# A change to a kernel

A Trainium2 kernel in Tile for eight cores. Each change is traced through the code before it is run; then its result is given, and at the end why.

## The inputs

From the reference program:

~~~python
D_MODEL = 1024
BATCH = 1
SEQ = 512
DEPTH = 1
N_META = 16
N_ATTN_HEADS = 16
QK_NOPE_DIM = 64
QK_ROPE_DIM = 32
QK_HEAD_DIM = QK_NOPE_DIM + QK_ROPE_DIM
V_HEAD_DIM = 64
Q_LORA_RANK = 384
KV_LORA_RANK = 256
ROPE_THETA = 10000.0
ATTN_WIDTH = N_ATTN_HEADS * V_HEAD_DIM
Q_BLOCK = 128
SSD_EXPAND = 2
SSD_WIDTH = SSD_EXPAND * D_MODEL
SSD_HEAD_DIM = 64
N_SSD_HEADS = SSD_WIDTH // SSD_HEAD_DIM
N_SSD_GROUPS = 4
D_STATE = 128
CONV_WIDTH = 5
CONV_DIM = SSD_WIDTH + 2 * N_SSD_GROUPS * D_STATE
CHUNK = 128
N_BRANCHES = 2
NORM_EPS = 1e-6
IN_SPLITS = (Q_LORA_RANK, KV_LORA_RANK, QK_ROPE_DIM, ATTN_WIDTH, SSD_WIDTH, CONV_DIM, 2 * N_SSD_HEADS, N_BRANCHES * D_MODEL)
IN_DIM = Q_LORA_RANK + KV_LORA_RANK + QK_ROPE_DIM + ATTN_WIDTH + SSD_WIDTH + CONV_DIM + 2 * N_SSD_HEADS + N_BRANCHES * D_MODEL
kernel_name = "hybrid_mla_ssd_meta_encoder"
_drawn_inputs = setup_float32
def setup_float32(seed: int = 0) -> dict:
    key = jax.random.key(0)
    ks = jax.random.split(key, 20)
    f32 = jnp.float32
    nrm = lambda k, shape, s: jax.random.normal(k, shape, f32) * s
    gain = lambda k, shape: 1.0 + 0.02 * jax.random.normal(k, shape, f32)
    u = jax.random.uniform(ks[10], (DEPTH, 2, N_SSD_HEADS), f32)
    dt0 = jnp.exp(u * (math.log(0.1) - math.log(0.001)) + math.log(0.001))
    dt_bias = dt0 + jnp.log(-jnp.expm1(-dt0))
    a_log = jnp.log(jax.random.uniform(ks[11], (DEPTH, 2, N_SSD_HEADS), f32, 1.0, 16.0))
    return {
        "x": jax.random.normal(ks[0], (BATCH, SEQ, D_MODEL), f32),
        "meta_tokens": nrm(ks[1], (N_META, D_MODEL), 1.0),
        "norm_w": gain(ks[2], (DEPTH, D_MODEL)),
        "w_in": nrm(ks[3], (DEPTH, D_MODEL, IN_DIM), D_MODEL ** -0.5),
        "q_norm_w": gain(ks[4], (DEPTH, Q_LORA_RANK)),
        "w_uq": nrm(ks[5], (DEPTH, Q_LORA_RANK, N_ATTN_HEADS * QK_HEAD_DIM), Q_LORA_RANK ** -0.5),
        "kv_norm_w": gain(ks[6], (DEPTH, KV_LORA_RANK)),
        "w_ukv": nrm(ks[7], (DEPTH, KV_LORA_RANK, N_ATTN_HEADS * (QK_NOPE_DIM + V_HEAD_DIM)), KV_LORA_RANK ** -0.5),
        "w_attn_proj": nrm(ks[8], (DEPTH, ATTN_WIDTH, D_MODEL), ATTN_WIDTH ** -0.5),
        "conv_w": nrm(ks[9], (DEPTH, CONV_WIDTH, CONV_DIM), CONV_WIDTH ** -0.5),
        "conv_b": nrm(ks[12], (DEPTH, CONV_DIM), 0.02),
        "dt_bias": dt_bias,
        "a_log": a_log,
        "d_skip": 1.0 + 0.1 * jax.random.normal(ks[13], (DEPTH, N_SSD_HEADS), f32),
        "ssd_norm_w": gain(ks[14], (DEPTH, SSD_WIDTH)),
        "w_ssd_proj": nrm(ks[15], (DEPTH, SSD_WIDTH, D_MODEL), SSD_WIDTH ** -0.5),
        "w_out": nrm(ks[16], (DEPTH, D_MODEL, D_MODEL), D_MODEL ** -0.5),
        "final_norm_w": gain(ks[17], (D_MODEL,)),
    }
def setup_float32(seed=0):
    import zlib
    import numpy as np
    out = dict(_drawn_inputs(seed))
    spreads = {}
    factors = {'meta_tokens': 3.518,
     'norm_w': 3.812,
     'q_norm_w': 8.0,
     'kv_norm_w': 8.0,
     'conv_b': 30.056,
     'ssd_norm_w': 46.888,
     'final_norm_w': 8.258,
     'd_skip': 8.0}
    for name, (base, spread) in spreads.items():
        noise = np.random.default_rng([zlib.crc32(name.encode()), seed]).standard_normal(out[name].shape)
        drawn = base * np.exp(spread * noise) if base else spread * noise
        out[name] = __import__('jax').numpy.asarray(drawn.astype(out[name].dtype))
    for name, factor in factors.items():
        out[name] = (out[name] * factor).astype(out[name].dtype)
    return out
def setup_inputs():
    return {k: jnp.asarray(v).astype(jnp.bfloat16) for k, v in setup_float32(0).items()}
~~~

## The kernel

This version passes the check below. Parts that the changes do not touch are left out, as marked.

~~~python
from contextlib import ExitStack
import numpy as np
import ml_dtypes
from concourse import mybir
import concourse.bass as bass
from concourse.libnrt import PhysicalAddress, get_dma_mask_from_physical, logical_to_physical_core_id
from concourse.kernels.custom_comms.operand import DstId, remote_transfer
BF = mybir.dt.bfloat16
F32 = mybir.dt.float32
AF = mybir.ActivationFunctionType
OP = mybir.AluOpType
AX = mybir.AxisListType
ALL = ("core_a", "core_b", "hbm")
GROUPS = [list(range(8))]
EPS = 1e-6
def input_shard_spec():
    return {
        "x": (None, ALL, None),
        "w_uq": (None, None, ALL),
        "w_ukv": (None, None, ALL),
        "a_log": (None, None, ALL),
        "d_skip": (None, ALL),
        "ssd_norm_w": (None, ALL),
    }
def _tables():
    i = np.arange(128)
    ident = np.eye(128)
# ... lines 28 to 43 left out
    sel = np.eye(64).reshape(64, 2, 32).astype(ml_dtypes.bfloat16)
    return sq, pair, ropeq, ropek, sel
def kernel(tc, ins, outs):
# ... lines 47 to 54 left out
    sel_d = nc.inline_tensor(sel_np, name="sel_table")
    wv = w_in.rearrange("(k p) c -> p k c", p=128)
    with tc.sbuf_pool(name="sb", bufs=1) as sb, tc.sbuf_pool(name="work", bufs=3) as wk, \
            tc.psum_pool(name="ps", bufs=8) as pp, tc.manual_schedule(), ExitStack() as stack:
        n = [0]
        def st(shape, dt=BF, name=None):
            n[0] += 1
            return sb.tile(shape, dt, name=name or f"t{n[0]}")
        def bank(name="bank"):
            return pp.tile([128, 512], F32, name=name, tag="bank")
        dma = nc.sync.dma_start
        V, S, P, T = nc.vector, nc.scalar, nc.gpsimd, nc.tensor
        def dep(a, b, kind="NoSync"):
            tc.add_manual_dep(a.ins, b.ins.name, mybir.DependencyInfo(
                getattr(mybir.DependencyClass, kind), mybir.DependencyReason.DATA), reason="order")
# ... lines 70 to 76 left out
        ident = tri[:, 0, :]
# ... lines 78 to 83 left out
        dma(out=xo[0:64, :], in_=x)
        sd(out=xo[64:80, :], in_=meta[:, :])
        dma(out=tri[:], in_=sq_d[:])
        sd(out=rowsv[:], in_=ins["norm_w"][0].rearrange("(a b) -> a b", b=128))
        wl = sb.tile([128, 8, 736], BF, name="wl", tag="wl")
        dma(out=wl[:, :, 0:288], in_=wv[:, :, 384:672])
        sd(out=alog[:], in_=ins["a_log"][0].unsqueeze(0).broadcast_to([128, 2, 4]))
        sd(out=dtb[:], in_=ins["dt_bias"][0].rearrange("a b -> (a b)").unsqueeze(0).broadcast_to([80, 64]))
        dma(out=wl[:, :, 288:352], in_=wv[:, :, 6816:6880])
        pid = nc.sync.partition_id()
        bcol = (pid % 2) * 512 + (pid // 2) * 128
        wbc_all = sb.tile([128, 2048], BF, name="wBC", tag="t1")
        wBC = wbc_all[:, 0:1024].rearrange("p (k c) -> p k c", k=8)
        wX = sb.tile([128, 8, 256], BF, name="wX", tag="t3")
        wZ = sb.tile([128, 8, 384], BF, name="wZ", tag="t5")
        wM = sb.tile([128, 8, 256], BF, name="wM", tag="t4")
        ropek = st([80, 64], F32, name="ropek")
        nrw = st([80, 640], name="nrw")
        dma(out=wX[:], in_=wv[:, :, bass.ds(pid * 256 + 3744, 256)])
        dma(out=ropek[:], in_=ropek_d[bass.ds(pid * 80, 80), :])
        dma(out=nrw[:, 384:640], in_=ins["kv_norm_w"][0:1, :].broadcast_to([80, 256]))
        dsk = st([128, 4], name="dsk")
        sel = st([64, 2, 4], name="sel")
# ... lines 107 to 109 left out
        wuq = st([128, 3, 2, 96], name="wuq")
        wukv = st([128, 2, 2, 128], name="wukv")
# ... lines 112 to 121 left out
        def more_loads(gate_on):
            first = dma(out=wl[:, :, 352:736], in_=wv[:, :, 0:384])
            dep(first, gate_on, "Sync")
            dma(out=nrw[:, 0:384], in_=ins["q_norm_w"][0:1, :].broadcast_to([80, 384]))
            dma(out=wZ[:, :, 0:256], in_=wv[:, :, bass.ds(pid * 256 + 1696, 256)])
            dma(out=wZ[:, :, 256:384], in_=wv[:, :, bass.ds(pid * 128 + 672, 128)])
            dma(out=wBC, in_=wv[:, :, bass.ds(bcol + 5792, 128)])
            dma(out=wuq[:], in_=ins["w_uq"][0].rearrange("(k p) (h c) -> p k h c", p=128, h=2))
            dma(out=wukv[:], in_=ins["w_ukv"][0].rearrange("(k p) (h c) -> p k h c", p=128, h=2))
            dma(out=cwr[1:6, 0:256], in_=cw[:, bass.ds(pid * 256, 256)])
            dma(out=cwr[1:6, 256:384], in_=cw[:, bass.ds(bcol + 2048, 128)])
            dma(out=cwr[0:1, 0:256], in_=cb[0:1, bass.ds(pid * 256, 256)])
            dma(out=cwr[0:1, 256:384], in_=cb[0:1, bass.ds(bcol + 2048, 128)])
            dma(out=rows2[:], in_=ins["ssd_norm_w"][0].rearrange("(a b) -> a b", b=128))
            dma(out=sel[:], in_=sel_d[:, :, bass.ds(pid * 4, 4)])
            dma(out=dsk[:], in_=ins["d_skip"][0:1, :].broadcast_to([128, 4]))
            dma(out=ropeq[:], in_=ropeq_d[:])
        def proj_loads(gate_on):
            first = dma(out=wM[:], in_=wv[:, :, bass.ds(pid * 256 + 6880, 256)])
            dep(first, gate_on, "Sync")
        def late_loads():
            for h in range(2):
                dma(out=xres[64 * h:64 * h + 64, :], in_=x[:, 512 * h:512 * h + 512])
                dma(out=fw[64 * h:64 * h + 64, :],
                    in_=ins["final_norm_w"][512 * h:512 * h + 512].unsqueeze(0).broadcast_to([64, 512]))
            dma(out=pair[:], in_=pair_d[:])
            late = []
            for dst, src, n_ in ((wS, wSv, 16), (wA, wAv, 8), (wO, wOv, 8)):
                for k in range(n_):
                    dd = dma(out=dst[:, k, :], in_=src[:, k, :])
                    if len(late) >= 3:
                        dep(dd, late[-3], "Sync")
                    late.append(dd)
# ... lines 155 to 162 left out
        def warm(cnt, cols=512):
            if not cnt:
                return
            b = bank("warm_ps")
            for _ in range(cnt):
                T.matmul(b[:, 0:cols], lhsT=ones[:], rhs=wd[:, 0:cols], start=True, stop=True)
        def rstd(dst, src, act=False):
            r_, n_ = dst.shape[0], dst.shape[1]
            if act:
                S.activation(dst, src, AF.Ln, bias=epst[0:r_, 0:1])
                S.activation(dst, dst, AF.Exp, scale=-0.5)
                return
            else:
                P.tensor_tensor(out=dst, in0=src, in1=epst[0:r_, 0:n_], op=OP.add)
            P.tensor_tensor(out=dst, in0=dst, in1=mhalf[0:r_, 0:n_], op=OP.pow)
        def hv(ap):
            return ap.rearrange("p (h q) -> p h q", h=4)
        def bc(ap, m=128):
            return ap.unsqueeze(2).broadcast_to([m, 4, 64])
        uT = st([128, 8, 528], name="uT")
        latT = st([128, 6, 8, 64], name="latT")
        grx = st([128, 8, 2, 64], name="grx")
        yrx = st([128, 8, 3, 64], name="yrx")
        orx = st([128, 8, 64], name="orx")
        BC = st([128, 2, 528], name="BC")
        bcm = st([128, 528], name="bcm")
        Bf, Cf = BC[:, 0], BC[:, 1, 16:528]
        cc = stack.enter_context(tc.collective(
            replica_groups=GROUPS, shared_outs=[uT[:], latT[:], grx[:], orx[:], yrx[:], BC[:]], sems=7))
        slots = list(cc.sems)
        def send(dst, src, pat_kind, pat):
            sem = slots.pop(0)
            inc = cc.remote_dma_broadcast_einops(dst, src, remote_sem=sem, **{pat_kind: pat})
            cc.wait_inc(sem, inc, acquire=[dst])
        def phys(arm, r):
            return logical_to_physical_core_id(arm.logical - arm.logical % 8 + r, arm.node_id_4, trn_type="TRN2")
        def pair_send():
            sem = slots.pop(0)
            for arm in tc.SwitchCoreId([mybir.EngineType.Pool]):
                rank = arm.logical % 8
                me = phys(arm, rank)
                parts, taken = [], 0
                for r in (rank, rank ^ 1):
                    pa = PhysicalAddress.from_phys(phys(arm, r))
                    free = get_dma_mask_from_physical(me, pa.phys) & ~taken
                    m = sum(1 << e for e in [e for e in range(16) if free >> e & 1][:8])
                    taken |= m
                    parts.append(remote_transfer(dst_ids=[DstId(rid=pa.rid, pnc=pa.pnc)], dma_engine_mask=m,
                                                 remote_sem=sem.sem, src=bcm[:], dst=BC[:, rank % 2, :]))
                cc.remote_dma_fused(parts)
            cc.wait_inc(sem, 16, acquire=[BC[:]])
        sqs = wk.tile([128, 1024], BF, name="sqs", bufs=1)
        S.activation(sqs[0:80, :], xo[:], AF.Square, scale=1.0 / 32, accum_out=st4[0:80, 0:1])
# ... lines 216 to 223 left out
        V.tensor_copy(out=vec[:], in_=rows_ps[:, 0:8])
        dg = st([80, 80], name="dg")
        V.tensor_scalar(out=dg[:], in0=ident[0:80, 0:80], scalar1=st4[0:80, 1:2], scalar2=None, op0=OP.mult)
# ... lines 227 to 237 left out
        def ux(k):
            return uT[:, k, 16:528]
        def lx(k, c=None):
            v = latT[:, k].rearrange("p r f -> p (r f)")
            return v if c is None else v[:, 128 * c:128 * c + 128]
# ... lines 243 to 249 left out
        kT = st([128, 2, 528], name="kT")
        Va = st([128, 5, 2, 64], name="Va")
        lo = st([128, 6, 80], name="lo")
# ... lines 253 to 255 left out
        P.tensor_copy(out=uT[:, :, 0:16], in_=uo[:, :, 64:80])
        def in_proj(*pairs, act=False, mid=None, late=None):
            bb = [(pad[nm], w, bank("in_ps"), bank("in_ps")) for nm, w in pairs]
            for kh in range(2):
                for pt, w, b, m in bb:
                    for k in range(4 * kh, 4 * kh + 4):
                        T.matmul(b[:, 0:264], lhsT=w[:, k, :], rhs=uT[:, k, 0:264], start=(k == 0), stop=(k == 7))
                        T.matmul(m[:, 0:264], lhsT=w[:, k, :], rhs=uT[:, k, 264:528], start=(k == 0), stop=(k == 7))
                        if mid and k % 2:
                            mid()
            if late is not None:
                late.extend(bb)
                return
            proj_out(bb, act)
        def proj_out(bb, act=False):
            for pt, w, b, m in bb:
                for o_, i_ in ((pt[:, 2:266], b[:, 0:264]), (pt[:, 266:530], m[:, 0:264])):
                    if act:
                        S.activation(o_, i_, AF.Copy)
                    else:
                        V.tensor_copy(out=o_, in_=i_)
# ... lines 277 to 285 left out
        V.tensor_tensor(out=dtr[:], in0=kps[0:80, 288:352], in1=dtb[:], op=OP.add)
# ... lines 287 to 289 left out
        V.tensor_tensor(out=kr1[:], in0=kps[0:80, 256:288], in1=ropek[:, 0:32], op=OP.mult)
        V.tensor_tensor(out=kr2[:, 0:16], in0=kps[0:80, 272:288], in1=ropek[:, 32:48], op=OP.mult)
        V.tensor_tensor(out=kr2[:, 16:32], in0=kps[0:80, 256:272], in1=ropek[:, 48:64], op=OP.mult)
        V.tensor_tensor(out=kpe[:], in0=kr1[:], in1=kr2[:], op=OP.add)
        rstd(st4[0:80, 5:6], st4[0:80, 4:5])
        V.scalar_tensor_tensor(out=lat[:, 384:640], in0=kps[0:80, 0:256], scalar=st4[0:80, 5:6], in1=nrw[:, 384:640], op0=OP.mult, op1=OP.mult)
        warm(6)
        in_proj(("x0", wX[:, :, 0:128]), ("x1", wX[:, :, 128:256]))
        lps = bank("lat_ps")
        lv = lps[:, 0:480].rearrange("p (a t) -> p a t", a=6)
        T.matmul(lv[0:64, 5, :], lhsT=dtl[:], rhs=ident[0:80, 0:80], start=True, stop=True)
        T.matmul(lv[64:96, 5, :], lhsT=kpe[:], rhs=ident[0:80, 0:80], start=True, stop=True)
        for a in (3, 4):
            T.matmul(lv[:, a, :], lhsT=lat[:, a * 128:(a + 1) * 128], rhs=ident[0:80, 0:80], start=True, stop=True)
        V.tensor_copy(out=lo[0:96, 5, :], in_=lv[0:96, 5, :])
        V.tensor_copy(out=lo[:, 3:5, :], in_=lv[:, 3:5, :])
        qps = bank("q_ps")
        for k in range(8):
            T.matmul(qps[0:80, 0:384], lhsT=uo[:, k, :], rhs=wl[:, k, 352:736], start=(k == 0), stop=(k == 7))
        S.activation(sqs[0:80, 0:384], qps[0:80, 0:384], AF.Square, scale=384.0 ** -0.5, accum_out=st4[0:80, 2:3])
        rstd(st4[0:80, 3:4], st4[0:80, 2:3])
        V.scalar_tensor_tensor(out=lat[:, 0:384], in0=qps[0:80, 0:384], scalar=st4[0:80, 3:4], in1=nrw[:, 0:384], op0=OP.mult, op1=OP.mult)
        diag = sb.tile([128, 20, 128], BF, name="diag", tag="t6")
        cvec = st([128, 20], F32, name="cvec")
        def mk_diag(j, E=None):
            for k in range(5):
                if E is None:
                    V.tensor_scalar(out=diag[:, 5 * j + k, :], in0=ident, scalar1=cvec[:, 6 * j + k + 1:6 * j + k + 2], scalar2=None, op0=OP.mult)
                else:
                    E.tensor_scalar(out=diag[:, 5 * j + k, :], in0=ident, scalar1=cvec[:, 6 * j + k + 1:6 * j + k + 2], scalar2=0.0, op0=OP.mult, op1=OP.add)
        zf = st([128, 3, 512], name="zf")
        def zproj(j):
            b = bank("z_ps")
            for k in range(8):
                T.matmul(b[:], lhsT=wZ[:, k, j * 128:(j + 1) * 128], rhs=ux(k), start=(k == 0), stop=(k == 7))
            S.activation(zf[:, j, :], b[:], AF.Silu)
        wpe = st([128, 3, 4, 32], name="wpe")
        wnp = st([128, 3, 2, 64], name="wnp")
        wkn = st([128, 2, 2, 64], name="wkn")
        wvv = st([128, 2, 2, 64], name="wvv")
        Bt = st([128, 5, 128], name="Bt")
        def conv(nm, j, lo_=0, mid=None):
            w_ = (528 - lo_) // (1 if lo_ else 2)
            bb = [bank("cv_ps") for _ in range(1 if lo_ else 2)]
            for k in range(5):
                for a, b in enumerate(bb):
                    o_ = lo_ + w_ * a
                    T.matmul(b[:, 0:w_], lhsT=diag[:, 5 * j + k, :], rhs=pad[nm][:, o_ + k:o_ + k + w_], start=(k == 0), stop=(k == 4))
                if mid and k == 2:
                    mid()
            return j, w_, bb
        def conv_act(cv, dst):
            j, w_, bb = cv
            for a, b in enumerate(bb):
                S.activation(dst[:, w_ * a:w_ * a + w_], b[:, 0:w_], AF.Silu, bias=cvec[:, 6 * j:6 * j + 1])
        def b_tok():
            b = bank("bt_ps")
            for c in range(4):
                T.matmul(b[:, c * 128:(c + 1) * 128], lhsT=Bf[:, 16 + c * 128:16 + (c + 1) * 128], rhs=ident, start=True, stop=True)
            S.activation(Bt[:, 1:5, :].rearrange("p a b -> p (a b)"), b[:], AF.Copy)
        xt = st([128, 5, 256], name="xt")
        xf = st([128, 2, 528], name="xf")
        def x_tok(t):
            b = bank("xt_ps")
            for c in range(4):
                T.matmul(b[:, c * 128:(c + 1) * 128], lhsT=xf[:, t, 16 + c * 128:16 + (c + 1) * 128], rhs=ident, start=True, stop=True)
            o_, i_ = xt[:, 1:5, t * 128:(t + 1) * 128], b[:].rearrange("p (c f) -> p c f", c=4)
            if t == 0:
                V.tensor_copy(out=o_, in_=i_)
            else:
                S.activation(o_, i_, AF.Copy)
        def meta_tok():
            b = bank("mt_ps")
            for i in range(3):
                T.matmul(b[0:16, i * 128:(i + 1) * 128], lhsT=(xf[:, i, 0:16] if i < 2 else Bf[:, 0:16]), rhs=ident, start=True, stop=True)
            V.tensor_copy(out=xt[0:16, 0, :], in_=b[0:16, 0:256])
            V.tensor_copy(out=Bt[0:16, 0, :], in_=b[0:16, 256:384])
        def qkv():
            kx, km = bank("kx_ps"), bank("km_ps")
            for k in range(2):
                T.matmul(kx[:], lhsT=wkn[:, k].rearrange("p a b -> p (a b)"), rhs=lx(3 + k), start=(k == 0), stop=(k == 1))
                T.matmul(km[:, 0:16], lhsT=wkn[:, k].rearrange("p a b -> p (a b)"), rhs=lo[:, 3 + k, 64:80], start=(k == 0), stop=(k == 1))
            for h in range(2):
                S.activation(kT[0:64, h, 0:512], kx[64 * h:64 * h + 64, :], AF.Copy)
                V.tensor_copy(out=kT[0:64, h, 512:528], in_=km[64 * h:64 * h + 64, 0:16])
            qn, qp = bank("qn_ps"), bank("qp_ps")
            for k in range(3):
                T.matmul(qp[:], lhsT=wpe[:, k].rearrange("p a b -> p (a b)"), rhs=lx(k), start=(k == 0), stop=(k == 2))
            for k in range(3):
                T.matmul(qn[:], lhsT=wnp[:, k].rearrange("p a b -> p (a b)"), rhs=lx(k), start=(k == 0), stop=(k == 2))
            r1 = wk.tile([64, 512], BF, name="r1", bufs=1)
            r2 = wk.tile([64, 512], BF, name="r2", bufs=1)
            V.tensor_tensor(out=r1[:], in0=qp[0:64, :], in1=ropeq[:, 0, :], op=OP.mult)
            V.tensor_tensor(out=r2[:], in0=qp[64:128, :], in1=ropeq[:, 1, :], op=OP.mult)
            S.activation(qT[0:64, 0, :], qn[0:64, :], AF.Copy)
            S.activation(qT[0:64, 1, :], qn[64:128, :], AF.Copy)
            for h in range(2):
                V.tensor_tensor(out=qT[64:96, h, :], in0=r1[32 * h:32 * h + 32, :], in1=r2[32 * h:32 * h + 32, :], op=OP.add)
        def vproj():
            vb, vm = bank("v_ps"), bank("vm_ps")
            for c in range(4):
                for k in range(2):
                    T.matmul(vb[:, c * 128:(c + 1) * 128], lhsT=lx(3 + k, c), rhs=wvv[:, k].rearrange("p a b -> p (a b)"),
                             start=(k == 0), stop=(k == 1))
            for k in range(2):
                T.matmul(vm[0:16, 0:128], lhsT=lo[:, 3 + k, 64:80], rhs=wvv[:, k].rearrange("p a b -> p (a b)"), start=(k == 0), stop=(k == 1))
            for h in range(2):
                S.activation(Va[:, 0:4, h, 0:64], vb[:].rearrange("p (c h q) -> p c h q", c=4, h=2)[:, :, h, :], AF.Copy)
            V.tensor_copy(out=Va[0:16, 4, :, 0:64], in_=vm[0:16, 0:128].rearrange("p (h q) -> p h q", h=2))
        SC = 96.0 ** -0.5
        mx = st([128, 8], F32, name="mx")
        mxm = st([128, 8], F32, name="mxm")
        nb = st([128, 8], F32, name="nb")
        ls = st([128, 8, 2], F32, name="ls")
        sms = st([128, 8, 16], F32, name="sms")
        pq_all = sb.tile([128, 5888], BF, name="Pq", tag="wl")
        Pq = pq_all[:, 0:4224].rearrange("p (i k) -> p i k", i=8)
        dl = sb.tile([128, 8, 128], BF, name="dl", tag="t2")
        def s_meta():
            b = bank("sm_ps")
            for i in range(8):
                h, c = divmod(i, 4)
                T.matmul(b[:, i * 16:i * 16 + 16], lhsT=qT[0:96, h, c * 128:(c + 1) * 128], rhs=kT[0:96, h, 512:528], start=True, stop=True)
            V.tensor_copy(out=sms[:].rearrange("p a b -> p (a b)"), in_=b[:, 0:128])
            V.tensor_reduce(out=mxm[:].unsqueeze(2), in_=sms[:], axis=AX.X, op=OP.max)
        sbk = {}
        def s_one(i):
            h, c = divmod(i, 4)
            b = sbk[i] = bank("s_ps")
            T.matmul(b[:], lhsT=qT[0:96, h, c * 128:(c + 1) * 128], rhs=kT[0:96, h, 0:512], start=True, stop=True)
            V.tensor_reduce(out=mx[:, i:i + 1], in_=b[:], axis=AX.X, op=OP.max)
        def s_exp(i):
            s_nb(i)
            s_ex(i)
        def s_nb(i):
            V.tensor_scalar(out=nb[:, i:i + 1], in0=mx[:, i:i + 1], scalar1=mxm[:, i:i + 1], scalar2=-SC, op0=OP.max, op1=OP.mult)
        def s_ex(i):
            S.activation(Pq[:, i, 0:512], sbk[i][:], AF.Exp, scale=SC, bias=nb[:, i:i + 1], accum_out=ls[:, i, 0:1])
        def s_meta_exp():
            V.scalar_tensor_tensor(out=sms[:], in0=sms[:], scalar=SC, in1=nb[:].unsqueeze(2).broadcast_to([128, 8, 16]), op0=OP.mult, op1=OP.add)
            S.activation(sms[:], sms[:], AF.Exp)
            V.tensor_copy(out=Pq[:, :, 512:528], in_=sms[:])
            V.tensor_reduce(out=ls[:, :, 1:2], in_=sms[:], axis=AX.X, op=OP.add)
        def s_norm():
            V.tensor_tensor(out=mx[:].unsqueeze(2), in0=ls[:, :, 0:1], in1=ls[:, :, 1:2], op=OP.add)
            V.reciprocal(out=mx[:], in_=mx[:])
            for i in range(8):
                V.tensor_scalar(out=dl[:, i, :], in0=ident, scalar1=mx[:, i:i + 1], scalar2=None, op0=OP.mult)
        expf = S.activation
        obk = {}
        PT = {}
        a2o = st([128, 8, 64], name="a2o")
        def p_t(t, e1=None):
            M = 128 if t < 4 else 16
            if t == 4:
                PT[t] = pq_all[:, 4224:5248].rearrange("p (h q) -> p h q", h=2)
            elif t < 2:
                PT[t] = (xwa, xwb)[t][:, 4:8, :].rearrange("p (h b) f -> p h (b f)", h=2)
            else:
                PT[t] = wk.tile([128, 2, 512], BF, name="PT", bufs=2)
            for h in range(2):
                b = bank("pt_ps")
                for c in range(4):
                    i = 4 * h + c
                    T.matmul(b[0:M, c * 128:(c + 1) * 128], lhsT=Pq[:, i, t * 128:t * 128 + M], rhs=dl[:, i, :], start=True, stop=True)
                if h and e1 is V:
                    V.tensor_copy(out=PT[t][0:M, h, :], in_=b[0:M, :])
                else:
                    S.activation(PT[t][0:M, h, :], b[0:M, :], AF.Copy)
        def pv(t, first=False, last=False):
            if first:
                obk[0] = bank("o_ps")
            M = 128 if t < 4 else 16
            for h in range(2):
                T.matmul(obk[0][64 * h:64 * h + 64, :], lhsT=Va[0:M, t, h, :], rhs=PT[t][0:M, h, :], start=first, stop=last)
        def attn_out():
            V.tensor_tensor(out=a2o[:].rearrange("p s f -> p (s f)"), in0=obk[0][:], in1=zf[:, 2, :], op=OP.mult)
            send(orx[:], a2o[:], "rearrange", "R p S f -> S p R f")
        a2g = st([128, 8, 2, 64], name="a2g")
        mgb = {}
        def gates(t, ks=range(8)):
            if 0 in ks:
                mgb[t] = bank("m_ps")
            b = mgb[t]
            for k in ks:
                T.matmul(b[:], lhsT=wM[:, k, t * 128:(t + 1) * 128], rhs=ux(k), start=(k == 0), stop=(k == 7))
            if 7 in ks:
                expf(a2g[:, :, t, :], b[:].rearrange("p (s f) -> p s f", s=8), AF.Tanh, scale=0.5)
        fac = st([128, 80], F32, name="fac")
        wfac = st([128, 28], F32, name="wfac")
        so = 48
        def factors():
            eb = bank("ex_ps")
            for o, w_, l_, d, c0, c1 in ((0, 16, T1[0], 0, 0, 4), (16, 12, T1[1], 1, 2, 5), (48, 16, T2[0], 0, 1, 5), (64, 16, T2[1], 1, 1, 5)):
                T.matmul(eb[:, o:o + w_], lhsT=l_, rhs=dAb[:, d, c0:c1, :], start=True, stop=True)
            T.matmul(eb[:, 28:52].rearrange("p (j d h) -> p j d h", j=3, d=2)[:, :, 0, :], lhsT=ones[:], rhs=dAb[:, 0, 1:4, :], start=True, stop=True)
            for j in range(2):
                T.matmul(eb[:, 32 + 8 * j:36 + 8 * j], lhsT=ones[:], rhs=dAb[:, 1, 3 - j, :], start=True, stop=True)
            expf(fac[:], eb[:, 0:80], AF.Exp)
        def wfacs():
            for o, w_, d, c0, c1 in ((0, 16, 0, 0, 4), (16, 12, 1, 2, 5)):
                V.tensor_tensor(out=wfac[:, o:o + w_].rearrange("p (c h) -> p c h", h=4),
                                in0=fac[:, o:o + w_].rearrange("p (c h) -> p c h", h=4), in1=dt[:, d, c0:c1, :], op=OP.mult)
        Gs = st([128, 4, 128], name="Gs")
        def gmat():
            gb = bank("g_ps")
            for c in range(4):
                T.matmul(gb[:, c * 128:(c + 1) * 128], lhsT=Bf[:, 16 + c * 128:16 + (c + 1) * 128], rhs=Cf[:, c * 128:(c + 1) * 128], start=True, stop=True)
            V.tensor_copy(out=Gs[:].rearrange("p c l -> p (c l)"), in_=gb[:])
        wt = sb.tile([128, 5, 4, 128], BF, name="wt", tag="t5")
        def dt_w(c):
            for d, o_ in ((0, wt[:, c - 1]), (1, wt[:, 4])):
                P.tensor_tensor(out=o_, in0=T2[d].unsqueeze(1).broadcast_to([128, 4, 128]),
                                in1=dt[:, d, c, :].unsqueeze(2).broadcast_to([128, 4, 128]), op=OP.mult)
            P.tensor_tensor(out=wt[:, c - 1], in0=wt[:, c - 1], in1=wt[:, 4], op=OP.add)
        Hin = sb.tile([128, 5, 2, 256], BF, name="Hin", tag="t6")
        xwa = sb.tile([128, 8, 256], BF, name="xwa", tag="t1")
        xwb = sb.tile([128, 8, 256], BF, name="xwb", tag="t3")
        xws = {}
        def weigh(d, E):
            for s_ in (range(0, 4) if d == 0 else (4, 3) if E is P else (2,)):
                M = 16 if s_ == 0 else 128
                col = 4 * s_ if d == 0 else 16 + 4 * (s_ - 2)
                xw = (xwa[:, s_, :] if d == 0 else xwb[:, s_ - 2, :])
                E.tensor_tensor(out=hv(xw[0:M, :]), in0=hv(xt[0:M, s_, :]), in1=bc(wfac[0:M, col:col + 4], M), op=OP.mult)
                xws[(d, s_)] = xw
        hb = {}
        def states():
            for j in range(1, 5):
                hb[j] = bank("h_ps")
                for d, s_ in ((0, j - 1), (1, 5 - j)):
                    if (d, s_) in xws:
                        M = 16 if s_ == 0 else 128
                        T.matmul(hb[j][:, 256 * d:256 * d + 256], lhsT=Bt[0:M, s_, :], rhs=xws[(d, s_)][0:M], start=True, stop=True)
        def recur(j):
            w_ = 512 if j < 4 else 256
            if j == 1:
                S.activation(Hin[:, 1].rearrange("p d f -> p (d f)"), hb[1][:], AF.Copy)
                return
            o_ = Hin[:, j].rearrange("p d f -> p (d f)")[:, 0:w_]
            i_ = Hin[:, j - 1].rearrange("p d f -> p (d f)")[:, 0:w_]
            col = 28 + 8 * (j - 2)
            ht = wk.tile([128, 512], F32, name="ht", bufs=1)
            V.tensor_tensor(out=ht[:, 0:w_].rearrange("p (h q) -> p h q", q=64), in0=i_.rearrange("p (h q) -> p h q", q=64),
                            in1=fac[:, col:col + w_ // 64].unsqueeze(2).broadcast_to([128, w_ // 64, 64]), op=OP.mult)
            V.tensor_tensor(out=o_, in0=ht[:, 0:w_], in1=hb[j][:, 0:w_], op=OP.add)
        ees = {}
        def seg(c):
            seg_mm(c)
            seg_ex(c)
        def seg_mm(c):
            sg = ees[c] = bank("seg_ps")
            for h in range(4):
                for d in range(2):
                    T.matmul(sg[:, h * 128:(h + 1) * 128], lhsT=ta[:, d, c - 1, h, :], rhs=T2[d], start=(d == 0), stop=(d == 1))
        def seg_ex(c):
            sg = ees[c]
            ees[c] = wk.tile([128, 4, 128], BF, name="ee", bufs=4)
            expf(ees[c][:].rearrange("p a b -> p (a b)"), sg[:], AF.Exp)
        def mmul(c):
            V.tensor_tensor(out=ees[c][:], in0=ees[c][:], in1=wt[:, c - 1], op=OP.mult)
            V.tensor_tensor(out=ees[c][:], in0=ees[c][:], in1=Gs[:, c - 1, :].unsqueeze(1).broadcast_to([128, 4, 128]), op=OP.mult)
# ... lines 552 to 555 left out
        def yoff(c):
            tts = yo_t[c] = []
            for d in ([0, 1] if c < 4 else [0]):
                fb = bank("yo_ps")
                T.matmul(fb[:, 0:256], lhsT=Cf[:, (c - 1) * 128:c * 128], rhs=Hin[:, c if d == 0 else 4 - c, d, :], start=True, stop=True)
                tt = wk.tile([128, 256], BF, name="tt", bufs=4)
                V.tensor_tensor(out=hv(tt[:]), in0=hv(fb[:, 0:256]), in1=bc(fac[:, so + 16 * d + 4 * (c - 1):so + 16 * d + 4 * c]), op=OP.mult)
                tts.append(tt)
# ... lines 564 to 583 left out
        def yssq(cs, act):
            if not ssqb:
                ssqb.append(bank("ssq_ps"))
            for t in range(2):
                T.matmul(ssqb[0][:, cs], lhsT=ones[:], rhs=yq[:, t, cs], start=(t == 0), stop=(t == 1))
            o_, i_ = a2y[:, cs.start // 64:cs.stop // 64, 2, :], ssqb[0][:, cs].rearrange("p (s f) -> p s f", f=64)
            if act:
                S.activation(o_, i_, AF.Copy)
            else:
                V.tensor_copy(out=o_, in_=i_)
        gate = sb.tile([128, 2, 512], BF, name="gate", tag="t4")
        def gate_in(br):
            b = bank("gt_ps")
            for h in range(2):
                for r in range(2):
                    for t in range(2):
                        T.matmul(b[64 * h:64 * h + 64, r * 256 + t * 128:r * 256 + t * 128 + 128],
                                 lhsT=grx[:, br * 4 + h * 2 + r, t, :], rhs=ident, start=True, stop=True)
            S.activation(gate[:, br, :], b[:], AF.Identity, bias=1.0)
        zproj(0)
        lps = bank("lat_ps")
        lv = lps[:, 0:240].rearrange("p (a t) -> p a t", a=3)
        for a in range(3):
            T.matmul(lv[:, a, :], lhsT=lat[:, a * 128:(a + 1) * 128], rhs=ident[0:80, 0:80], start=True, stop=True)
        lo_ev = V.tensor_copy(out=lo[:, 0:3, :], in_=lv)
        send(latT[:], lo[:, :, 0:64], "repeat", "R p k t -> S p k R t")
        proj_loads(lo_ev)
        late_loads()
        zproj(1)
        cv_ps = bank("cvv_ps")
        for j in range(3):
            T.matmul(cv_ps[:, j * 6:j * 6 + 6], lhsT=cwr[:, j * 128:j * 128 + 128], rhs=ident[0:6, 0:6], start=True, stop=True)
        T.matmul(cv_ps[:, 18:20], lhsT=rows2[:], rhs=ident[0:2, 0:2], start=True, stop=True)
        V.tensor_copy(out=cvec[:], in_=cv_ps[:, 0:20])
        for j in (2, 0, 1):
            mk_diag(j)
        in_proj(("BC", wBC))
        zproj(2)
        conv_act(conv("BC", 2), bcm[:])
        P.tensor_copy(out=wnp[:], in_=wuq[:, :, :, 0:64])
        P.tensor_copy(out=wpe[:, :, 0:2, :], in_=wuq[:, :, :, 64:96])
        P.tensor_copy(out=wpe[:, :, 2:4, 0:16], in_=wuq[:, :, :, 80:96])
        P.tensor_copy(out=wpe[:, :, 2:4, 16:32], in_=wuq[:, :, :, 64:80])
        P.tensor_copy(out=wkn[:], in_=wukv[:, :, :, 0:64])
        P.tensor_copy(out=wvv[:], in_=wukv[:, :, :, 64:128])
        dskv = st([128, 2], F32, name="dskv")
        dskd = st([128, 2, 128], name="dskd")
        for a in range(2):
            P.tensor_copy(out=dskv[64 * a:64 * a + 64, :], in_=dsk[64 * a:64 * a + 64, :].rearrange("p (t a) -> p a t", a=2)[:, a, :])
        for t in range(2):
            P.tensor_scalar(out=dskd[:, t, :], in0=ident, scalar1=dskv[:, t:t + 1], scalar2=0.0, op0=OP.mult, op1=OP.add)
        for h in range(2):
            P.tensor_copy(out=kT[64:96, h, 0:512].rearrange("p (r f) -> p r f", r=8), in_=latT[64:96, 5])
            P.tensor_copy(out=kT[64:96, h, 512:528], in_=lo[64:96, 5, 64:80])
        dp = bank("dt_ps")
        selv = sel[:].rearrange("p d h -> p (d h)")
        for c in range(4):
            T.matmul(dp[:, c * 8:c * 8 + 8], lhsT=latT[0:64, 5, 2 * c:2 * c + 2, :].rearrange("p r f -> p (r f)"), rhs=selv, start=True, stop=True)
        T.matmul(dp[0:16, 32:40], lhsT=lo[0:64, 5, 64:80], rhs=selv, start=True, stop=True)
        V.tensor_copy(out=dt[:, :, 1:5, :], in_=dp[:, 0:32].rearrange("p (c d h) -> p d c h", c=4, d=2))
        V.tensor_copy(out=dt[0:16, :, 0, :], in_=dp[0:16, 32:40].rearrange("p (d h) -> p d h", d=2))
        dA = st([128, 2, 5, 4], F32, name="dA")
        for d in range(2):
            V.scalar_tensor_tensor(out=dA[:, d], in0=dt[:, d], scalar=-1.0,
                                   in1=ea[:, d].unsqueeze(1).broadcast_to([128, 5, 4]), op0=OP.mult, op1=OP.mult)
        dAb = st([128, 2, 5, 4], name="dAb")
        V.tensor_copy(out=dAb[:], in_=dA[:])
        ta = st([128, 2, 4, 4, 128], name="ta")
        def mk_ta(c):
            for d in range(2):
                P.tensor_tensor(out=ta[:, d, c - 1], in0=T1[d].unsqueeze(1).broadcast_to([128, 4, 128]),
                                in1=dAb[:, d, c, :].unsqueeze(2).broadcast_to([128, 4, 128]), op=OP.mult)
        mk_ta(2)
        pair_send()
        mk_ta(1)
        qkv()
        mk_ta(3)
        mk_ta(4)
        dt_w(2)
        cx0 = conv("x0", 0)
        conv_act(cx0, xf[:, 0, :])
        s_meta()
        s_one(0)
        cx1 = conv("x1", 1)
        conv_act(cx1, xf[:, 1, :])
        s_one(1)
        x_tok(0)
        S.preload_act_table_set("exp_and_others")
        s_exp(0)
        factors()
        s_one(2)
        s_exp(1)
        x_tok(1)
        wfacs()
        b_tok()
        todo = iter(range(3, 8))
        def s_next():
            i = next(todo)
            s_one(i)
            s_exp(i - 1)
        gmat()
        s_next()
        vproj()
        gates(0)
        s_next()
        meta_tok()
        weigh(0, V)
        weigh(1, P)
        for c in (1, 3, 4):
            dt_w(c)
        s_next()
        seg_mm(2)
        s_next()
        seg_mm(1)
        s_next()
        s_nb(7)
        s_meta_exp()
        s_ex(7)
        weigh(1, V)
        seg_ex(2)
        seg_ex(1)
        gates(1, range(0, 4))
        s_norm()
        states()
        gates(1, range(4, 8))
        recur(1)
        mmul(2)
        recur(2)
        p_t(4)
        p_t(0)
        recur(3)
        p_t(1)
        yoff(2)
        mmul(1)
        recur(4)
        send(grx[:], a2g[:], "rearrange", "R p S a f -> S p R a f")
        seg(3)
        ychunk(2)
        p_t(2)
        yoff(1)
        mmul(3)
# ... lines 725 to 747 left out
        def ysp(g, ks=range(4)):
            if 0 in ks:
                ysb[g] = bank("ysp_ps")
            for k in ks:
                kt = 4 * g + k
                for h in range(2):
                    T.matmul(ysb[g][64 * h:64 * h + 64, :], lhsT=yrx[:, kt // 2, kt % 2, :], rhs=wS[:, kt, 512 * h:512 * h + 512], start=(k == 0), stop=(k == 3))
        def ysum(g):
            if g == 0:
                V.tensor_scalar(out=acc[:], in0=ysb[g][:], scalar1=rg[:, 0:1], scalar2=None, op0=OP.mult)
            else:
                V.scalar_tensor_tensor(out=acc[:], in0=ysb[g][:], scalar=rg[:, g:g + 1], in1=acc[:], op0=OP.mult, op1=OP.add)
        yab = [bank("ya_ps"), bank("ya_ps")]
        def yap(q):
            for k in range(8):
                for h in range(2):
                    T.matmul(yab[q][64 * h:64 * h + 64, 0:256], lhsT=orx[:, k, :], rhs=wA[:, k, 512 * h + 256 * q:512 * h + 256 * q + 256],
                             start=(k == 0), stop=(k == 7))
# ... lines 766 to 772 left out
        V.tensor_tensor(out=mixa[:, 0:256], in0=yab[0][:, 0:256], in1=gate[:, 0, 0:256], op=OP.mult)
        ysq = yrx[0:1, :, 2, :].rearrange("p (g e) f -> p g e f", e=2)
        V.tensor_tensor(out=rsum[:], in0=ysq[:, :, 0, :].unsqueeze(2).broadcast_to([1, 4, 2, 64]),
                        in1=ysq[:, :, 1, :].unsqueeze(2).broadcast_to([1, 4, 2, 64]), op=OP.add)
        V.tensor_tensor(out=mixa[:, 256:512], in0=yab[1][:, 0:256], in1=gate[:, 0, 256:512], op=OP.mult)
        acc = sb.tile([128, 512], F32, name="acc", tag="t2")
# ... lines 779 to 788 left out
        P.tensor_tensor(out=mixs[:], in0=acc[:], in1=gate[:, 1, :], op=OP.mult)
        V.scalar_tensor_tensor(out=mixu, in0=ysb[2][:], scalar=rg[:, 2:3], in1=gate[:, 1, :], op0=OP.mult, op1=OP.mult)
# ... lines 791 to 793 left out
        def mix(q):
            cs = slice(256 * q, 256 * q + 256)
            V.scalar_tensor_tensor(out=mixt[:, cs], in0=ysb[3][:, cs], scalar=rg[:, 3:4], in1=gate[:, 1, cs], op0=OP.mult, op1=OP.mult)
            for j in range(2):
                jj = 2 * q + j
                for i, src in enumerate((mixa, mixu, mixs, mixt)):
                    T.matmul(mtb[q][:, j * 128:(j + 1) * 128], lhsT=src[:, jj * 128:(jj + 1) * 128], rhs=ident, start=(i == 0), stop=(i == 3))
            S.activation(mT[:, 2 * q:2 * q + 2].rearrange("p a b c -> p (a b c)"), mtb[q][:, 0:256], AF.Copy, scale=0.5)
        def outp(q, js):
            for j in js:
                for hh in range(2):
                    for h in range(2):
                        T.matmul(ob[q][64 * h:64 * h + 64, 0:256], lhsT=mT[:, j, hh, :],
                                 rhs=wO[:, hh * 4 + j, 512 * h + 256 * q:512 * h + 256 * q + 256], start=False, stop=(j == 3 and hh == 1))
# ... lines 808 to 825 left out
        V.tensor_scalar(out=fo[:], in0=hf[:], scalar1=st4[:, 10:11], scalar2=None, op0=OP.mult)
        frx = sb.tile([128, 8, 512], BF, name="frx", tag="wl")
        stack.pop_all().close()
        with tc.collective(replica_groups=GROUPS, shared_outs=[frx[:]], sems=2) as c2:
            for arm in tc.SwitchCoreId([mybir.EngineType.Pool, mybir.EngineType.SP]):
# ... lines 831 to 836 left out
                else:
                    c2.wait_entry_barrier(synchronizes=[frx[:]])
                    for q, (lo_, hi_) in enumerate(((0, 1), (1, 4), (4, 8))):
                        if q:
                            c2.wait_inc(c2.sems[q - 1], sum(bin(m_).count("1") for m_ in masks[lo_:hi_]), acquire=[frx[:, lo_:hi_, :]])
                        for h in range(2):
                            ps_, cs = slice(64 * h, 64 * h + 64), slice(512 * h, 512 * h + 512)
# ... lines 844 to 848 left out
~~~

## The check

Each version is built for the chip and then run in the instruction-level simulator with its race detector on. The run must end, and the outputs must be finite and agree with the reference within bounds. A version can fail by a data race, a semaphore race, a deadlock, NaN or inf, wrong values, a read of memory that it has not written, or a refusal by the build. The simulator fills memory that was never written with NaN and refuses most reads of bytes that still belong to an earlier tile. Tile gives a tile its slot at its first write; tiles of one tag take their slots in the order in which the code first writes them, while other ready work may be reordered; a deadlock over slots is found when the kernel is built.

## Change 1, to the kernel above

~~~diff
--- before.py
+++ after.py
@@ -126,6 +126,7 @@
             dma(out=wZ[:, :, 0:256], in_=wv[:, :, bass.ds(pid * 256 + 1696, 256)])
             dma(out=wZ[:, :, 256:384], in_=wv[:, :, bass.ds(pid * 128 + 672, 128)])
             dma(out=wBC, in_=wv[:, :, bass.ds(bcol + 5792, 128)])
+            dma(out=sel[:], in_=sel_d[:, :, bass.ds(pid * 4, 4)])
             dma(out=wuq[:], in_=ins["w_uq"][0].rearrange("(k p) (h c) -> p k h c", p=128, h=2))
             dma(out=wukv[:], in_=ins["w_ukv"][0].rearrange("(k p) (h c) -> p k h c", p=128, h=2))
             dma(out=cwr[1:6, 0:256], in_=cw[:, bass.ds(pid * 256, 256)])
@@ -133,7 +134,6 @@
             dma(out=cwr[0:1, 0:256], in_=cb[0:1, bass.ds(pid * 256, 256)])
             dma(out=cwr[0:1, 256:384], in_=cb[0:1, bass.ds(bcol + 2048, 128)])
             dma(out=rows2[:], in_=ins["ssd_norm_w"][0].rearrange("(a b) -> a b", b=128))
-            dma(out=sel[:], in_=sel_d[:, :, bass.ds(pid * 4, 4)])
             dma(out=dsk[:], in_=ins["d_skip"][0:1, :].broadcast_to([128, 4]))
             dma(out=ropeq[:], in_=ropeq_d[:])
         def proj_loads(gate_on):
@@ -188,7 +188,7 @@
         bcm = st([128, 528], name="bcm")
         Bf, Cf = BC[:, 0], BC[:, 1, 16:528]
         cc = stack.enter_context(tc.collective(
-            replica_groups=GROUPS, shared_outs=[uT[:], latT[:], grx[:], orx[:], yrx[:], BC[:]], sems=7))
+            replica_groups=GROUPS, shared_outs=[uT[:], latT[:], grx[:], orx[:], yrx[:], BC[:]], sems=8))
         slots = list(cc.sems)
         def send(dst, src, pat_kind, pat):
             sem = slots.pop(0)
@@ -303,6 +303,7 @@
             T.matmul(lv[:, a, :], lhsT=lat[:, a * 128:(a + 1) * 128], rhs=ident[0:80, 0:80], start=True, stop=True)
         V.tensor_copy(out=lo[0:96, 5, :], in_=lv[0:96, 5, :])
         V.tensor_copy(out=lo[:, 3:5, :], in_=lv[:, 3:5, :])
+        send(latT[:, 3:6], lo[:, 3:6, 0:64], "repeat", "R p k t -> S p k R t")
         qps = bank("q_ps")
         for k in range(8):
             T.matmul(qps[0:80, 0:384], lhsT=uo[:, k, :], rhs=wl[:, k, 352:736], start=(k == 0), stop=(k == 7))
@@ -412,6 +413,7 @@
                 T.matmul(b[:, i * 16:i * 16 + 16], lhsT=qT[0:96, h, c * 128:(c + 1) * 128], rhs=kT[0:96, h, 512:528], start=True, stop=True)
             V.tensor_copy(out=sms[:].rearrange("p a b -> p (a b)"), in_=b[:, 0:128])
             V.tensor_reduce(out=mxm[:].unsqueeze(2), in_=sms[:], axis=AX.X, op=OP.max)
+            return b
         sbk = {}
         def s_one(i):
             h, c = divmod(i, 4)
@@ -425,29 +427,31 @@
             V.tensor_scalar(out=nb[:, i:i + 1], in0=mx[:, i:i + 1], scalar1=mxm[:, i:i + 1], scalar2=-SC, op0=OP.max, op1=OP.mult)
         def s_ex(i):
             S.activation(Pq[:, i, 0:512], sbk[i][:], AF.Exp, scale=SC, bias=nb[:, i:i + 1], accum_out=ls[:, i, 0:1])
-        def s_meta_exp():
-            V.scalar_tensor_tensor(out=sms[:], in0=sms[:], scalar=SC, in1=nb[:].unsqueeze(2).broadcast_to([128, 8, 16]), op0=OP.mult, op1=OP.add)
-            S.activation(sms[:], sms[:], AF.Exp)
-            V.tensor_copy(out=Pq[:, :, 512:528], in_=sms[:])
-            V.tensor_reduce(out=ls[:, :, 1:2], in_=sms[:], axis=AX.X, op=OP.add)
-        def s_norm():
-            V.tensor_tensor(out=mx[:].unsqueeze(2), in0=ls[:, :, 0:1], in1=ls[:, :, 1:2], op=OP.add)
-            V.reciprocal(out=mx[:], in_=mx[:])
-            for i in range(8):
+        def s_norm(h):
+            r = slice(4 * h, 4 * h + 4)
+            V.scalar_tensor_tensor(out=sms[:, r], in0=sms[:, r], scalar=SC, in1=nb[:, r].unsqueeze(2).broadcast_to([128, 4, 16]), op0=OP.mult, op1=OP.add)
+            S.activation(sms[:, r], sms[:, r], AF.Exp)
+            V.tensor_copy(out=Pq[:, r, 512:528], in_=sms[:, r])
+            V.tensor_reduce(out=ls[:, r, 1:2], in_=sms[:, r], axis=AX.X, op=OP.add)
+            V.tensor_tensor(out=mx[:, r].unsqueeze(2), in0=ls[:, r, 0:1], in1=ls[:, r, 1:2], op=OP.add)
+            V.reciprocal(out=mx[:, r], in_=mx[:, r])
+            for i in range(4 * h, 4 * h + 4):
                 V.tensor_scalar(out=dl[:, i, :], in0=ident, scalar1=mx[:, i:i + 1], scalar2=None, op0=OP.mult)
         expf = S.activation
         obk = {}
         PT = {}
         a2o = st([128, 8, 64], name="a2o")
-        def p_t(t, e1=None):
+        def p_t(t, hs=(0, 1), e1=None):
             M = 128 if t < 4 else 16
-            if t == 4:
+            if t in PT:
+                pass
+            elif t == 4:
                 PT[t] = pq_all[:, 4224:5248].rearrange("p (h q) -> p h q", h=2)
             elif t < 2:
                 PT[t] = (xwa, xwb)[t][:, 4:8, :].rearrange("p (h b) f -> p h (b f)", h=2)
             else:
                 PT[t] = wk.tile([128, 2, 512], BF, name="PT", bufs=2)
-            for h in range(2):
+            for h in hs:
                 b = bank("pt_ps")
                 for c in range(4):
                     i = 4 * h + c
@@ -478,14 +482,15 @@
         fac = st([128, 80], F32, name="fac")
         wfac = st([128, 28], F32, name="wfac")
         so = 48
-        def factors():
-            eb = bank("ex_ps")
+        def factors(sm):
+            eb = sm[:, 128:208]
             for o, w_, l_, d, c0, c1 in ((0, 16, T1[0], 0, 0, 4), (16, 12, T1[1], 1, 2, 5), (48, 16, T2[0], 0, 1, 5), (64, 16, T2[1], 1, 1, 5)):
                 T.matmul(eb[:, o:o + w_], lhsT=l_, rhs=dAb[:, d, c0:c1, :], start=True, stop=True)
             T.matmul(eb[:, 28:52].rearrange("p (j d h) -> p j d h", j=3, d=2)[:, :, 0, :], lhsT=ones[:], rhs=dAb[:, 0, 1:4, :], start=True, stop=True)
             for j in range(2):
                 T.matmul(eb[:, 32 + 8 * j:36 + 8 * j], lhsT=ones[:], rhs=dAb[:, 1, 3 - j, :], start=True, stop=True)
-            expf(fac[:], eb[:, 0:80], AF.Exp)
+        def fac_exp(sm):
+            expf(fac[:], sm[:, 128:208], AF.Exp)
         def wfacs():
             for o, w_, d, c0, c1 in ((0, 16, 0, 0, 4), (16, 12, 1, 2, 5)):
                 V.tensor_tensor(out=wfac[:, o:o + w_].rearrange("p (c h) -> p c h", h=4),
@@ -606,35 +611,24 @@
         for a in range(3):
             T.matmul(lv[:, a, :], lhsT=lat[:, a * 128:(a + 1) * 128], rhs=ident[0:80, 0:80], start=True, stop=True)
         lo_ev = V.tensor_copy(out=lo[:, 0:3, :], in_=lv)
-        send(latT[:], lo[:, :, 0:64], "repeat", "R p k t -> S p k R t")
+        send(latT[:, 0:3], lo[:, 0:3, 0:64], "repeat", "R p k t -> S p k R t")
         proj_loads(lo_ev)
         late_loads()
         zproj(1)
+        S.activation(wnp[:], wuq[:, :, :, 0:64], AF.Copy)
+        S.activation(wpe[:, :, 0:2, :], wuq[:, :, :, 64:96], AF.Copy)
+        S.activation(wpe[:, :, 2:4, 0:16], wuq[:, :, :, 80:96], AF.Copy)
+        S.activation(wpe[:, :, 2:4, 16:32], wuq[:, :, :, 64:80], AF.Copy)
+        S.activation(wkn[:], wukv[:, :, :, 0:64], AF.Copy)
+        S.activation(wvv[:], wukv[:, :, :, 64:128], AF.Copy)
+        for h in range(2):
+            P.tensor_copy(out=kT[64:96, h, 0:512].rearrange("p (r f) -> p r f", r=8), in_=latT[64:96, 5])
+            P.tensor_copy(out=kT[64:96, h, 512:528], in_=lo[64:96, 5, 64:80])
         cv_ps = bank("cvv_ps")
         for j in range(3):
             T.matmul(cv_ps[:, j * 6:j * 6 + 6], lhsT=cwr[:, j * 128:j * 128 + 128], rhs=ident[0:6, 0:6], start=True, stop=True)
         T.matmul(cv_ps[:, 18:20], lhsT=rows2[:], rhs=ident[0:2, 0:2], start=True, stop=True)
         V.tensor_copy(out=cvec[:], in_=cv_ps[:, 0:20])
-        for j in (2, 0, 1):
-            mk_diag(j)
-        in_proj(("BC", wBC))
-        zproj(2)
-        conv_act(conv("BC", 2), bcm[:])
-        P.tensor_copy(out=wnp[:], in_=wuq[:, :, :, 0:64])
-        P.tensor_copy(out=wpe[:, :, 0:2, :], in_=wuq[:, :, :, 64:96])
-        P.tensor_copy(out=wpe[:, :, 2:4, 0:16], in_=wuq[:, :, :, 80:96])
-        P.tensor_copy(out=wpe[:, :, 2:4, 16:32], in_=wuq[:, :, :, 64:80])
-        P.tensor_copy(out=wkn[:], in_=wukv[:, :, :, 0:64])
-        P.tensor_copy(out=wvv[:], in_=wukv[:, :, :, 64:128])
-        dskv = st([128, 2], F32, name="dskv")
-        dskd = st([128, 2, 128], name="dskd")
-        for a in range(2):
-            P.tensor_copy(out=dskv[64 * a:64 * a + 64, :], in_=dsk[64 * a:64 * a + 64, :].rearrange("p (t a) -> p a t", a=2)[:, a, :])
-        for t in range(2):
-            P.tensor_scalar(out=dskd[:, t, :], in0=ident, scalar1=dskv[:, t:t + 1], scalar2=0.0, op0=OP.mult, op1=OP.add)
-        for h in range(2):
-            P.tensor_copy(out=kT[64:96, h, 0:512].rearrange("p (r f) -> p r f", r=8), in_=latT[64:96, 5])
-            P.tensor_copy(out=kT[64:96, h, 512:528], in_=lo[64:96, 5, 64:80])
         dp = bank("dt_ps")
         selv = sel[:].rearrange("p d h -> p (d h)")
         for c in range(4):
@@ -653,65 +647,80 @@
             for d in range(2):
                 P.tensor_tensor(out=ta[:, d, c - 1], in0=T1[d].unsqueeze(1).broadcast_to([128, 4, 128]),
                                 in1=dAb[:, d, c, :].unsqueeze(2).broadcast_to([128, 4, 128]), op=OP.mult)
+        for j in (2, 0, 1):
+            mk_diag(j)
         mk_ta(2)
+        mk_ta(1)
+        dskv = st([128, 2], F32, name="dskv")
+        dskd = st([128, 2, 128], name="dskd")
+        for a in range(2):
+            P.tensor_copy(out=dskv[64 * a:64 * a + 64, :], in_=dsk[64 * a:64 * a + 64, :].rearrange("p (t a) -> p a t", a=2)[:, a, :])
+        for t in range(2):
+            P.tensor_scalar(out=dskd[:, t, :], in0=ident, scalar1=dskv[:, t:t + 1], scalar2=0.0, op0=OP.mult, op1=OP.add)
+        in_proj(("BC", wBC))
+        zproj(2)
+        vproj()
+        conv_act(conv("BC", 2), bcm[:])
         pair_send()
-        mk_ta(1)
         qkv()
         mk_ta(3)
         mk_ta(4)
         dt_w(2)
         cx0 = conv("x0", 0)
         conv_act(cx0, xf[:, 0, :])
-        s_meta()
+        sm = s_meta()
+        factors(sm)
         s_one(0)
         cx1 = conv("x1", 1)
         conv_act(cx1, xf[:, 1, :])
+        S.preload_act_table_set("exp_and_others")
+        fac_exp(sm)
         s_one(1)
+        s_exp(0)
         x_tok(0)
-        S.preload_act_table_set("exp_and_others")
-        s_exp(0)
-        factors()
         s_one(2)
         s_exp(1)
         x_tok(1)
         wfacs()
         b_tok()
-        todo = iter(range(3, 8))
-        def s_next():
-            i = next(todo)
-            s_one(i)
-            s_exp(i - 1)
+        s_one(3)
+        s_exp(2)
+        gates(0, range(0, 4))
         gmat()
-        s_next()
-        vproj()
-        gates(0)
-        s_next()
-        meta_tok()
+        s_one(4)
+        s_exp(3)
         weigh(0, V)
         weigh(1, P)
         for c in (1, 3, 4):
             dt_w(c)
-        s_next()
+        gates(0, range(4, 8))
+        s_one(5)
+        s_exp(4)
+        s_norm(0)
+        meta_tok()
         seg_mm(2)
-        s_next()
+        s_one(6)
+        s_exp(5)
+        gates(1, range(0, 4))
+        s_one(7)
+        s_exp(6)
         seg_mm(1)
-        s_next()
-        s_nb(7)
-        s_meta_exp()
-        s_ex(7)
+        gates(1, range(4, 8))
         weigh(1, V)
+        s_exp(7)
+        s_norm(1)
         seg_ex(2)
         seg_ex(1)
-        gates(1, range(0, 4))
-        s_norm()
+        p_t(0, (0,))
+        p_t(4, (0,))
         states()
-        gates(1, range(4, 8))
         recur(1)
         mmul(2)
         recur(2)
-        p_t(4)
-        p_t(0)
+        p_t(0, (1,))
+        p_t(4, (1,))
         recur(3)
+        p_t(1)
         p_t(1)
         yoff(2)
         mmul(1)
~~~

### Trace

1. The hunks in order.
 - `more_loads`: the `sel` DMA moves ahead of `wuq` on the sync queue.
 - Collective: `sems=7` becomes `sems=8`.
 - After the `lo` evictions: a new `send(latT[:, 3:6], lo[:, 3:6, 0:64], ...)`.
 - `s_meta` returns its bank.
 - `s_meta_exp` and `s_norm` merge into `s_norm(h)`, over four rows each of `sms`, `nb`, `ls`, `mx`, `Pq`, `dl`.
 - `p_t` takes `hs` and keeps an existing `PT[t]`.
 - `factors(sm)` writes columns 128:208 of the `sm_ps` bank; `fac_exp` reads them.
 - The late send shrinks to `latT[:, 0:3]`.
 - The `wuq`/`wukv` splits move from Pool to ScalarE. The `kT` rope copies, `dt` block, `mk_diag`, `dskd`, `in_proj(("BC", wBC))`, `zproj(2)` and `vproj` are reordered.
 - The main sequence is reordered: `gates`, `meta_tok`, `weigh`, `s_norm`, `seg_mm`, `p_t`; `p_t(1)` appears twice.

2. `sel` move. The destination is a private `[64, 2, 4]` tile and its only printed reader is `selv`, in the `dt` matmuls. The load only comes earlier on its queue, so the read stays ordered by Tile.

3. Sends. Does the split leave a slot or a byte uncovered? One send becomes two, and seven semaphores become eight, so `slots.pop(0)` gains one entry for one added send. The k ranges 0:3 and 3:6 cover all six rows of `latT`. The early source: `lo[0:96, 5, :]` and `lo[:, 3:5, :]` are written just above. Partitions 96:128 of row 5 are not written by a printed line; lines 253-255, directly after `lo` is created, are left out, and the old send read those bytes too. A fill there would precede both sends. The printed lines cannot say more.

4. Could the early wait block Pool into a cycle? After it, Pool runs the two operations of `rstd(st4[0:80, 3:4], ...)`, which feed `lat[:, 0:384]` and the second send. Every core issues its first send from data that needs no later exchange, then waits. The first wait is therefore met on all cores, then the second. `pair_send` needs `bcm`, made from `wBC`, `diag` and `cvec`, none of which needs the partner. No cycle.

5. ScalarE splits. `wnp`, `wpe`, `wkn`, `wvv` are SBUF to SBUF with `AF.Copy`; the Trainium skill's ScalarE page says copy is in every table set. `wpe` slots 0:2, then 2:4 in halves 0:16 and 16:32, are all written before `qkv`; `wvv` before the moved `vproj`. `vproj` reads `lx(3)`, `lx(4)` (first send) and `lo[:, 3:5, 64:80]`, all available. The Pool copies into `kT[64:96]` follow the sends and read row 5.

6. Tag slots. `diag` (t6) is last read by `conv("x1", 1)`, before `recur(1)` writes `Hin`. `wZ` (t5) is last read by `zproj(2)`, before `dt_w(2)` writes `wt`. `wBC` (t1) and `wX` (t3) are finished before `weigh`. `wM` (t4) is finished by `gates(1, range(4, 8))`, before `gate`. Each order survives the move.

7. `factors(sm)`. Columns: 128+0:16, +16:28, +28:48 (d=0 at 28, 36, 44; d=1 at 32, 40), +48:80; every one of the 80 read by `fac_exp` is written. `s_meta` fills 0:128 of the same bank with closed single matmuls, so a later `start=True` clearing the bank's written bits, as the Trainium skill's PSUM page describes, costs no partial sum. Does the VectorE copy of `b[:, 0:128]` collide with the new matmuls? Both are accesses of one tile, and Tile orders same-bank pairs of two engines within a tensor. The table preload now precedes `fac_exp`, after the last Silu.

8. Banks, by first write: `sm, s0, cv, cv, s1, xt, s2, xt, bt`. The ninth needs one free slot, and that of `sm`, last read by `fac_exp`, which is issued before, can serve. Middle: `s3, m0, g, s4, s5, mt, seg2, s6, m1, s7, seg1`; at `seg_mm(1)` the live ones are `seg2`, `m1`, `s7`, `seg1`, four of eight. End: `pt, pt, h1..h4`, plus `seg` banks read by `seg_ex(2)` and `seg_ex(1)` issued before. No allocation waits on a later reader.

9. `s_norm`. h=0 runs after `s_exp(4)`: `nb[:, 0:4]`, `ls[:, 0:4, 0]` exist, and `mx[:, 0:4]` has had its last use in `s_nb(3)`. h=1 runs after `s_exp(7)`. Shapes are `[128, 4, 16]` and `[128, 4, 1]`. `p_t(0, (0,))` and `p_t(4, (0,))` use i=0..3 only, and `Pq[:, 0:4, 512:528]` is written by `s_norm(0)`.

10. `p_t(0)` before `states`: `PT[0]` is `xwa[:, 4:8]`, while `weigh(0)` uses `xwa` rows 0:4; disjoint. The second `p_t(1)` rewrites equal values. A left-out call in 725-747 that passed `e1` by position would now bind to `hs`; it is not visible.

11. The moved `meta_tok`. It holds `V.tensor_copy(out=xt[0:16, 0, :], in_=b[0:16, 0:256])` and the write of `Bt[0:16, 0, :]`. Who reads these? `states` reads `Bt[0:16, 0]`, still later. `weigh(0, V)` loops `range(0, 4)`:
 - s_=0: M=16, col=0, reads `xt[0:16, 0, :]`, writes `xwa[0:16, 0, :]`.
 - s_=1, 2: M=128, reads `xt[:, 1]`, `xt[:, 2]`, written by `x_tok`.
 - s_=3: reads `xt[:, 3]`, also written.

12. Is `xt[0:16, 0, :]` written before that first trip? The old order was `meta_tok()`, then `weigh(0, V)`. The new order is `s_exp(3)`, `weigh(0, V)`, ..., `s_norm(0)`, `meta_tok()`. `x_tok` writes only `xt[:, 1:5, ...]`. No other printed line writes row 0; left-out 552-555 and 564-583 lie among the output helpers and show no name. `xt` comes from `st`, under its own name with `bufs=1`, so no earlier tile's bytes lie there: the memory was never written. Both instructions are on VectorE, and Tile orders the later write after the read, so it does not race; it is simply too late.

13. Consequence. The read returns the NaN fill; `xwa[0:16, 0, :]` becomes NaN. `states` with j=1 takes `(0, 0)` into `hb[1][:, 0:256]`, contracting 16 partitions, so every row is NaN. `recur(1)` copies it to `Hin[:, 1]`, and `recur(2)` onward carries it into the forward states and outputs.

14. Weighing. The unwritten `xt` row is met on every schedule, on every core, and no printed line closes it. Splits, banks and semaphores close; the two unseen spots are weaker. Since unwritten SBUF holds NaN rather than another tile's bytes, the forecast is that NaN appears on the way, with a reported unwritten read as the near alternative.

Verdict before the run: it produces NaN or inf (chance of passing: 4 in 100).

### Result

The version read memory that it had not written, or went out of bounds.

~~~text
concourse.bass_interp.WorkerFailure: Worker process crashed during simulation: 1 (exit code 1), 2 (exit code 1), 3 (exit code 1), 4 (exit code 1), 5 (exit code 1), 8 (exit code 1)
Worker 1 raised RuntimeError: Attempt to read data for sbuf tensor xt_340 (id: 71) accessed memory that's uninitialized
(The other workers' errors are in this exception's `raised`, and on stderr.)
~~~

## Trying a fix

Step 12 found this fault. The tensor `xt_340` is `xt`: its row `xt[0:16, 0, :]` is still unwritten when `weigh(0, V)` reads it, because `meta_tok()` was moved after it. The repair must put that writer first again; `xf` and `Bf` are ready there.

~~~diff
--- before.py
+++ after.py
@@ -690,4 +690,5 @@
         s_one(4)
         s_exp(3)
+        meta_tok()
         weigh(0, V)
         weigh(1, P)
@@ -698,5 +699,4 @@
         s_exp(4)
         s_norm(0)
-        meta_tok()
         seg_mm(2)
         s_one(6)
~~~

Both copies of `meta_tok` now precede `weigh(0, V)` on VectorE, so the read finds written data. Its bank comes between `s4` and `s5`, where only `m0` and `s4` also stay live, so eight banks suffice. The other moved readers have earlier writers, and the repeated `p_t(1)` rewrites equal values. The remaining risk is a race or value error beyond the point where the first run stopped, which weighs lightly. Chance of passing: 87 in 100.

The patched version passed the check.

The run confirms that the patched order passes; the patched version was not run on a chip. The patch cures the fault: `xt[0:16, 0, :]` is filled before its first reader, and no order is added beyond that. It gives up only the later place of `meta_tok()`, behind `s_norm(0)`. The repeated `p_t(1)` stays as redundant work, and no run tested the other hunks alone.

## Why change 1 failed

The deciding rule comes from the check's text: a version can fail by a read of memory that it has not written. A later write on the same engine cannot supply an earlier read. Before the change, `meta_tok()` stood directly ahead of `weigh(0, V)`, and that order protected the read.

A chip would be harmed (not run): by the code's order `xwa[0:16, 0, :]` would be computed from bytes that are not the meta tokens, and `states` feeds them into `hb[1]`.

The trace in hindsight. Step 12 decides the case, and the passing run bears it out. The reported outcome differs from the forecast's wording.

Step 13, "The read returns the NaN fill", and step 14, "the forecast is that NaN appears on the way", are false: the simulator refused the read itself, which step 14 held only as "the near alternative". The spread of NaN through `xwa`, `hb[1]` and `Hin` that step 13 draws from it therefore did not take place in the run.

Step 4, "then waits", is false: `cc.wait_inc`, as called here, executes nothing and holds no engine; later accesses of the acquired buffers wait. Its list for `bcm` also omits `uT`, which `in_proj` reads.

Steps 3, 10 and 12 leaned on left-out lines. The repair, which moves only `meta_tok()`, settles step 12; the patched version keeps the `lo` source of step 3 and the `p_t` signature of step 10, so neither fails in the simulator.

To carry over. When a reorder moves a helper that fills one slice of a tile, such as row 0 of `xt`, run each reader's loop from its first index and check that the slice's writer still precedes it.
